# Padded spacing for the high-half weight tiles of the FFN up-projection in the raw-Bass trunk kernel

A Trainium2 kernel in raw Bass, reviewed for correctness before it was run.

## The reference

~~~python
import jax, jax.numpy as jnp
from jax import lax
import numpy as np
D_MODEL = 1024
BATCH = 1
SEQ = 256
DEPTH = 4
N_MIXERS = 3
N_SB = (DEPTH + 2) // 3
N_ML = (DEPTH + 1) // 3
N_MLA = DEPTH // 3
BLOCK_Q = 128
EPS = 1e-6
SB_HEADS = 16
SB_HEAD_DIM = D_MODEL // SB_HEADS
ML_HEADS = 8
ML_V_DIM = D_MODEL // ML_HEADS
ML_QK_DIM = ML_V_DIM // 2
ML_CHUNK = 64
ML_CONV = 4
ML_QK_COLS = 2 * ML_HEADS * ML_QK_DIM
ML_IN_COLS = ML_QK_COLS + 2 * D_MODEL + 2 * ML_HEADS
MLA_HEADS = 16
MLA_NOPE = 64
MLA_ROPE = 32
MLA_V = 64
MLA_Q_RANK = 384
MLA_KV_RANK = 256
MLA_IN_COLS = MLA_Q_RANK + MLA_KV_RANK + MLA_ROPE
ROPE_THETA = 10000.0
D_FF = 2816
kernel_name = 'interleaved_sb_mlstm_mla_macaron'
def rmsnorm(x, g):
    xf = x.astype(jnp.float32)
    y = xf * lax.rsqrt(jnp.mean(xf * xf, axis=-1, keepdims=True) + EPS)
    return (y * g.astype(jnp.float32)).astype(x.dtype)
def swiglu(x, wi, wo):
    gate, up = jnp.split(x @ wi, 2, axis=-1)
    return (jax.nn.silu(gate) * up) @ wo
def sweep_query_blocks(block_fn, q):
    B, H, S, d = q.shape
    nb = S // BLOCK_Q
    qb = q.reshape(B, H, nb, BLOCK_Q, d).transpose(2, 0, 1, 3, 4)
    starts = jnp.arange(nb, dtype=jnp.int32) * BLOCK_Q
    out = lax.map(lambda a: block_fn(a[0], a[1]), (qb, starts))
    return out.transpose(1, 2, 0, 3, 4).reshape(B, H, S, out.shape[-1])
def stick_breaking_attention(x, w_in, w_out):
    B, S, _ = x.shape
    q, k, v = jnp.split(x @ w_in, 3, axis=-1)
    to_heads = lambda t: t.reshape(B, S, SB_HEADS, SB_HEAD_DIM).transpose(0, 2, 1, 3)
    q, k, v = to_heads(q), to_heads(k), to_heads(v)
    scale = SB_HEAD_DIM ** -0.5
    key_pos = jnp.arange(S, dtype=jnp.int32)
    def block(qb, start):
        z = jnp.einsum('bhqd,bhkd->bhqk', qb, k, preferred_element_type=jnp.float32) * scale
        q_pos = start + jnp.arange(BLOCK_Q, dtype=jnp.int32)
        strict = key_pos[None, :] < q_pos[:, None]
        log_beta = jax.nn.log_sigmoid(z)
        log_fail = jnp.where(strict, jax.nn.log_sigmoid(-z), 0.0)
        between = lax.cumsum(log_fail, axis=3, reverse=True) - log_fail
        w = jnp.where(strict, jnp.exp(log_beta + between), 0.0)
        return jnp.einsum('bhqk,bhkd->bhqd', w.astype(v.dtype), v)
    o = sweep_query_blocks(block, q)
    return o.transpose(0, 2, 1, 3).reshape(B, S, D_MODEL) @ w_out
def causal_depthwise_conv(x, w):
    K, C = w.shape
    return lax.conv_general_dilated(x, w[:, None, :].astype(x.dtype), window_strides=(1,),
                                    padding=[(K - 1, 0)],
                                    dimension_numbers=('NWC', 'WIO', 'NWC'),
                                    feature_group_count=C)
def mlstm(x, w_in, conv_w, b_igate, b_fgate, head_gain, w_out):
    B, S, _ = x.shape
    H, dk, dv, L = ML_HEADS, ML_QK_DIM, ML_V_DIM, ML_CHUNK
    f32 = jnp.float32
    p = x @ w_in
    qk, v, o_pre, gates = jnp.split(p, [ML_QK_COLS, ML_QK_COLS + D_MODEL, ML_QK_COLS + 2 * D_MODEL], axis=-1)
    qk = jax.nn.silu(causal_depthwise_conv(qk, conv_w))
    q, k = jnp.split(qk, 2, axis=-1)
    i_pre, f_pre = jnp.split(gates, 2, axis=-1)
    log_i = (i_pre + b_igate).astype(f32)
    log_f = jax.nn.log_sigmoid((f_pre + b_fgate).astype(f32))
    nc = S // L
    def chunks(t, d):
        return t.astype(f32).reshape(B, nc, L, H, d).transpose(1, 0, 3, 2, 4)
    qc = chunks(q * (dk ** -0.5), dk)
    kc = chunks(k, dk)
    vc = chunks(v, dv)
    lic = log_i.reshape(B, nc, L, H).transpose(1, 0, 3, 2)
    lfc = log_f.reshape(B, nc, L, H).transpose(1, 0, 3, 2)
    causal = jnp.tril(jnp.ones((L, L), dtype=bool))
    def step(carry, inp):
        C, n, m = carry
        qb, kb, vb, li, lf = inp
        b = jnp.cumsum(lf, axis=-1)
        dmat = jnp.where(causal, b[..., :, None] - b[..., None, :] + li[..., None, :], -jnp.inf)
        inter = b + m[..., None]
        m_t = jnp.maximum(jnp.max(dmat, axis=-1), inter)
        wt = jnp.exp(dmat - m_t[..., None])
        a = jnp.exp(inter - m_t)
        s = jnp.einsum('bhtd,bhsd->bhts', qb, kb) * wt
        num = jnp.einsum('bhts,bhsv->bhtv', s, vb) + a[..., None] * jnp.einsum('bhtd,bhdv->bhtv', qb, C)
        den = jnp.sum(s, axis=-1) + a * jnp.einsum('bhtd,bhd->bht', qb, n)
        h = num / jnp.maximum(jnp.abs(den), jnp.exp(-m_t))[..., None]
        b_last = b[..., -1]
        g = b_last[..., None] - b + li
        m_new = jnp.maximum(b_last + m, jnp.max(g, axis=-1))
        decay = jnp.exp(b_last + m - m_new)
        wk = jnp.exp(g - m_new[..., None])
        C_new = decay[..., None, None] * C + jnp.einsum('bhs,bhsd,bhsv->bhdv', wk, kb, vb)
        n_new = decay[..., None] * n + jnp.einsum('bhs,bhsd->bhd', wk, kb)
        return (C_new, n_new, m_new), h
    init = (jnp.zeros((B, H, dk, dv), f32), jnp.zeros((B, H, dk), f32), jnp.zeros((B, H), f32))
    _, hs = lax.scan(step, init, (qc, kc, vc, lic, lfc))
    h = hs.transpose(1, 0, 3, 2, 4).reshape(B, S, H, dv)
    h = rmsnorm(h, head_gain).reshape(B, S, D_MODEL).astype(x.dtype)
    return (jax.nn.sigmoid(o_pre) * h) @ w_out
def apply_rope(t, positions):
    half = t.shape[-1] // 2
    inv = ROPE_THETA ** (-jnp.arange(half, dtype=jnp.float32) / half)
    ang = positions.astype(jnp.float32)[:, :, None, None] * inv
    cos, sin = jnp.cos(ang), jnp.sin(ang)
    t1, t2 = jnp.split(t.astype(jnp.float32), 2, axis=-1)
    return jnp.concatenate([t1 * cos - t2 * sin, t1 * sin + t2 * cos], axis=-1).astype(t.dtype)
def mla(x, positions, w_in, g_q, w_uq, g_kv, w_ukv, w_out):
    B, S, _ = x.shape
    H = MLA_HEADS
    c_q, c_kv, k_r = jnp.split(x @ w_in, [MLA_Q_RANK, MLA_Q_RANK + MLA_KV_RANK], axis=-1)
    qh = (rmsnorm(c_q, g_q) @ w_uq).reshape(B, S, H, MLA_NOPE + MLA_ROPE)
    q_nope, q_rope = jnp.split(qh, [MLA_NOPE], axis=-1)
    q = jnp.concatenate([q_nope, apply_rope(q_rope, positions)], axis=-1)
    kvh = (rmsnorm(c_kv, g_kv) @ w_ukv).reshape(B, S, H, MLA_NOPE + MLA_V)
    k_nope, v = jnp.split(kvh, [MLA_NOPE], axis=-1)
    k_rope = apply_rope(k_r[:, :, None, :], positions)
    k = jnp.concatenate([k_nope, jnp.broadcast_to(k_rope, (B, S, H, MLA_ROPE))], axis=-1)
    q, k, v = (t.transpose(0, 2, 1, 3) for t in (q, k, v))
    scale = (MLA_NOPE + MLA_ROPE) ** -0.5
    key_pos = jnp.arange(S, dtype=jnp.int32)
    def block(qb, start):
        s = jnp.einsum('bhqd,bhkd->bhqk', qb, k, preferred_element_type=jnp.float32) * scale
        q_pos = start + jnp.arange(BLOCK_Q, dtype=jnp.int32)
        s = jnp.where(key_pos[None, :] <= q_pos[:, None], s, -jnp.inf)
        p = jax.nn.softmax(s, axis=-1)
        return jnp.einsum('bhqk,bhkd->bhqd', p.astype(v.dtype), v)
    o = sweep_query_blocks(block, q)
    return o.transpose(0, 2, 1, 3).reshape(B, S, H * MLA_V) @ w_out
def setup_inputs(seed: int = 0) -> dict:
    key = jax.random.key(seed)
    ks = iter(jax.random.split(key, 32))
    D = D_MODEL
    def w(shape, fan_in):
        return jax.random.normal(next(ks), shape, jnp.float32) * (fan_in ** -0.5)
    def gain(shape):
        return 1.0 + 0.01 * jax.random.normal(next(ks), shape, jnp.float32)
    x = jax.random.normal(next(ks), (BATCH, SEQ, D), jnp.float32)
    positions = jnp.broadcast_to(jnp.arange(SEQ, dtype=jnp.int32)[None, :], (BATCH, SEQ))
    return {
        'x': x,
        'positions': positions,
        'ln_ffn1': gain((DEPTH, D)),
        'ffn1_wi': w((DEPTH, D, 2 * D_FF), D),
        'ffn1_wo': w((DEPTH, D_FF, D), D_FF),
        'ln_mix': gain((DEPTH, D)),
        'ln_ffn2': gain((DEPTH, D)),
        'ffn2_wi': w((DEPTH, D, 2 * D_FF), D),
        'ffn2_wo': w((DEPTH, D_FF, D), D_FF),
        'sb_w_in': w((N_SB, D, 3 * D), D),
        'sb_w_out': w((N_SB, D, D), D),
        'ml_w_in': w((N_ML, D, ML_IN_COLS), D),
        'ml_conv_w': w((N_ML, ML_CONV, ML_QK_COLS), ML_CONV),
        'ml_b_igate': 0.1 * jax.random.normal(next(ks), (N_ML, ML_HEADS), jnp.float32),
        'ml_b_fgate': jnp.linspace(3.0, 6.0, ML_HEADS, dtype=jnp.float32)[None, :]
                      + 0.1 * jax.random.normal(next(ks), (N_ML, ML_HEADS), jnp.float32),
        'ml_head_gain': gain((N_ML, ML_HEADS, ML_V_DIM)),
        'ml_w_out': w((N_ML, D, D), D),
        'mla_w_in': w((N_MLA, D, MLA_IN_COLS), D),
        'mla_g_q': gain((N_MLA, MLA_Q_RANK)),
        'mla_w_uq': w((N_MLA, MLA_Q_RANK, MLA_HEADS * (MLA_NOPE + MLA_ROPE)), MLA_Q_RANK),
        'mla_g_kv': gain((N_MLA, MLA_KV_RANK)),
        'mla_w_ukv': w((N_MLA, MLA_KV_RANK, MLA_HEADS * (MLA_NOPE + MLA_V)), MLA_KV_RANK),
        'mla_w_out': w((N_MLA, MLA_HEADS * MLA_V, D), MLA_HEADS * MLA_V),
        'ln_final': gain((D,)),
    }
def reference(x, positions, ln_ffn1, ffn1_wi, ffn1_wo, ln_mix, ln_ffn2, ffn2_wi, ffn2_wo,
              sb_w_in, sb_w_out,
              ml_w_in, ml_conv_w, ml_b_igate, ml_b_fgate, ml_head_gain, ml_w_out,
              mla_w_in, mla_g_q, mla_w_uq, mla_g_kv, mla_w_ukv, mla_w_out,
              ln_final):
    h = x
    for i in range(DEPTH):
        h = h + 0.5 * swiglu(rmsnorm(h, ln_ffn1[i]), ffn1_wi[i], ffn1_wo[i])
        u = rmsnorm(h, ln_mix[i])
        j = i // N_MIXERS
        kind = i % N_MIXERS
        if kind == 0:
            mix = stick_breaking_attention(u, sb_w_in[j], sb_w_out[j])
        elif kind == 1:
            mix = mlstm(u, ml_w_in[j], ml_conv_w[j], ml_b_igate[j], ml_b_fgate[j],
                        ml_head_gain[j], ml_w_out[j])
        else:
            mix = mla(u, positions, mla_w_in[j], mla_g_q[j], mla_w_uq[j], mla_g_kv[j],
                      mla_w_ukv[j], mla_w_out[j])
        h = h + mix
        h = h + 0.5 * swiglu(rmsnorm(h, ln_ffn2[i]), ffn2_wi[i], ffn2_wo[i])
    return rmsnorm(h, ln_final)
_drawn_inputs = setup_inputs
def setup_inputs(seed=0):
    import zlib
    import numpy as np
    out = dict(_drawn_inputs(seed))
    spreads = {}
    factors = {'ln_ffn1': 6.359,
     'ln_mix': 4.24,
     'ln_ffn2': 7.535,
     'ml_b_igate': 64.0,
     'ml_head_gain': 64.0,
     'mla_g_q': 31.171,
     'mla_g_kv': 29.129,
     'ln_final': 31.772}
    for name, (base, spread) in spreads.items():
        noise = np.random.default_rng([zlib.crc32(name.encode()), seed]).standard_normal(out[name].shape)
        drawn = base * np.exp(spread * noise) if base else spread * noise
        out[name] = __import__('jax').numpy.asarray(drawn.astype(out[name].dtype))
    for name, factor in factors.items():
        out[name] = (out[name] * factor).astype(out[name].dtype)
    return out
~~~

## The kernel before

This version passed the check below.

Parts that the change does not touch are left out, as marked.

~~~python
import math
from contextlib import ExitStack
import concourse.bass as bass
from concourse import mybir
F32 = mybir.dt.float32
F32R = mybir.dt.float32r
BF16 = mybir.dt.bfloat16
I32 = mybir.dt.int32
ACT = mybir.ActivationFunctionType
ALU = mybir.AluOpType
AX = mybir.AxisListType.X
P = 128
SEQ = 256
TT = SEQ // P
D = 1024
KD = D // P
NCOL = 512
HALVES = D // NCOL
EPS = 1e-6
DEPTH = 4
D_FF = 2816
FC = 256
CHUNKS = D_FF // FC
RING = 3
PCOLS = 2048
SHIFT, STEP = 16, 32
MIX_COLS = 15680
NEG = -1e30
SB_HEADS = 16
SB_SCALE = 64 ** -0.5
ML_HEADS = 8
ML_SCALE = 64 ** -0.5
MLA_HEADS = 16
NOPE, ROPE, VD = 64, 32, 64
QK = NOPE + ROPE
HALF = ROPE // 2
Q_RANK, KV_RANK = 384, 256
MLA_IN = Q_RANK + KV_RANK + ROPE
MLA_SCALE = QK ** -0.5
ROPE_THETA = 10000.0
TWO_PI = 6.283185307179586
TWO_PI_PARTS = (6.28125, 0.0019350051879882812, 3.019916050561733e-07)
ROUND = 1.5 * 2.0 ** 23
SIN_MAX = 3.1415925
GROUP = 4
ROW_KINDS = ('sb', 'ffn')
KT0, KT1 = (0, NCOL, 2 * NCOL, 2 * NCOL + 256), (256, NCOL + 256, 384, NCOL + 384)
GROUPS = [(t, nh) for nh in range(HALVES) for t in range(TT)]
FILL_BANK = {"ffn": (0, 1, 2, 3), None: (0, 1, 2, 7)}
UP = ((0, 1), (4, 5))
OWN = 1000
LAST_GROUPS = (0, 2, 1, 3)
GAIN_FFN1, GAIN_MIX, GAIN_FFN2 = 0, DEPTH * KD, 2 * DEPTH * KD
GAIN_Q, GAIN_KV, GAIN_HEAD, CONV_W = 0, 3, 5, 13
N_GAINS_1 = 3 * DEPTH * KD
N_GAINS_2 = CONV_W + 4 * KD
def halves(n):
    return (0, n // 2), (n // 2, n)
class Sub:
    pass
class Piece:
    def __init__(self, tiles, cols, gain, sources, views=None, at=0, step=0, hi_at=0, hi_step=0):
        self.tiles, self.cols, self.gain, self.sources, self.views = tiles, cols, gain, sources, views
        self.at, self.step = at, step
        self.hi_at, self.hi_step = hi_at, hi_step
    def lo(self, k):
        return slice(self.at + k * (self.cols + self.step), self.at + k * (self.cols + self.step) + self.cols)
    def hi(self, k):
        return slice(self.hi_at + k * (self.cols + self.hi_step), self.hi_at + k * (self.cols + self.hi_step) + self.cols)
def rope_twice(raw, hi, lo):
    a = raw[:, 0:3 * GROUP * QK].rearrange("p (n d) -> p n d", d=QK)
    b, c = (v[:, 0:3 * NCOL].rearrange("p (n d) -> p n d", d=P) for v in (hi, lo))
    return [(a[:, :, 0:QK], b[:, :, 0:QK], c[:, :, 0:QK]), (a[:, :, NOPE:QK], b[:, :, QK:P], c[:, :, QK:P])]
def keys_first(raw, hi, lo):
    a = raw[:, 0:2 * NCOL].rearrange("p (k h d) -> p k h d", k=2, h=GROUP)
    b, c = (v[:, 0:2 * NCOL].rearrange("p (k s h d) -> p k s h d", k=2, s=2, h=GROUP) for v in (hi, lo))
    return [(a[:, :, :, s * NOPE:(s + 1) * NOPE], b[:, :, s, :, :], c[:, :, s, :, :]) for s in range(2)]
def rows_piece(w, k0, tiles, c0, cols, gain, views=None, moved=False):
    v = w.rearrange("(k p) n -> p k n", p=P)
    if tiles > 1:
        cut = [(a, b, 0, cols) for a, b in ((0, tiles // 2), (tiles // 2, tiles))]
    else:
        cut = [(0, 1, a, b) for a, b in halves(cols)]
    return Piece(tiles, cols, gain,
                 [(a, b, ca, cb, v[:, k0 + a:k0 + b, c0 + ca:c0 + cb]) for a, b, ca, cb in cut], views,
                 *((SHIFT, STEP, SHIFT, STEP) if moved else ()))
def up_piece(wi, c, part, gain):
    v = wi.rearrange("(k p) (s n) -> p k s n", p=P, s=2)
    return Piece(4, 2 * FC, gain,
                 [(0, 4, s * FC, (s + 1) * FC, v[:, 4 * part:4 * part + 4, s, bass.ds(c * FC, FC)])
                  for s in range(2)], at=SHIFT, step=STEP)
def down_piece(wo, c):
    return Piece(2, D, None,
                 [(j, j + 1, 0, D, wo[bass.ds(c * FC + j * P, P), :].rearrange("(k p) n -> p k n", k=1))
                  for j in range(2)])
def trunk(nc, x, positions, ln_ffn1, ffn1_wi, ffn1_wo, ln_mix, ln_ffn2, ffn2_wi, ffn2_wo,
          sb_w_in, sb_w_out, ml_w_in, ml_conv_w, ml_b_igate, ml_b_fgate, ml_head_gain, ml_w_out,
          mla_w_in, mla_g_q, mla_w_uq, mla_g_kv, mla_w_ukv, mla_w_out, ln_final, out):
    ctx = ExitStack()
    with ctx:
        def sb(name, shape, dt=F32):
            return ctx.enter_context(nc.sbuf_tensor(name, shape, dt))
        def sem(name):
            return ctx.enter_context(nc.semaphore(name))
        raw = sb("raw", [P, RING, PCOLS])
        whi = sb("whi", [P, RING, PCOLS + P], F32R)
        wlo = sb("wlo", [P, RING, PCOLS + P], F32R)
        h = sb("h", [P, TT, D])
        xT = sb("xT", [P, KD, 2, SEQ], F32R)
        xT_hi, xT_lo = xT[:, :, 0, :], xT[:, :, 1, :]
        hid = sb("hid", [P, 2, SEQ])
        silu = sb("silu", [P, 2, SEQ])
        low = sb("low", [P, 2, 2, SEQ])
        tri_work = low[:, 0, :, 0:P]
        gate_in_T = sb("gate_in_T", [P, 2, SEQ])
        hidT_hi = sb("hidT_hi", [P, FC // P, SEQ], F32R)
        hidT_lo = sb("hidT_lo", [P, FC // P, SEQ], F32R)
        y = sb("y", [P, TT, D])
        gains1 = sb("gains1", [P, N_GAINS_1])
        gains2 = sb("gains2", [P, N_GAINS_2])
        ident = sb("ident", [P, P])
        ident_b = sb("ident_b", [P, P], BF16)
        neg_tri = sb("neg_tri", [P, P], F32R)
        neg_ones = sb("neg_ones", [P, P], F32R)
        sp_hi = sb("sp_hi", [P, 3 * NCOL], F32R)
        sp_lo = sb("sp_lo", [P, 3 * NCOL], F32R)
        ones = sb("ones", [P, P])
        diag = sb("diag", [P, TT, P])
        rows = sb("rows", [P, SEQ])
        mask = sb("mask", [P, 6, NCOL], BF16)
        minus_half = sb("minus_half", [P, 16])
        gate_bias = sb("gate_bias", [ML_HEADS, 2])
        ssq = sb("ssq", [P, TT])
        mean_sq = sb("mean_sq", [P, TT])
        rstd = sb("rstd", [P, TT])
        pos_i = sb("pos_i", [P, TT], I32)
        mix = sb("mix", [P, MIX_COLS])
        lw_dram = nc.dram_tensor("lw_dram", (ML_HEADS, SEQ), F32).ap()
        psum = ctx.enter_context(nc.psum_tensor("psum", [P, 8, NCOL], F32))
        def carve(start, *dims):
            n = 1
            for d in dims:
                n *= d
            assert start + n <= MIX_COLS, (start, n)
            v = mix[:, start:start + n]
            if len(dims) == 2:
                v = v.rearrange("p (a b) -> p a b", a=dims[0])
            if len(dims) == 3:
                v = v.rearrange("p (a b c) -> p a b c", a=dims[0], b=dims[1])
            return v, start + n
        stage, at0 = carve(0, TT, NCOL)
        qT, at = carve(at0, KD, SEQ)
        kT, at = carve(at, KD, SEQ)
        v_sb, at = carve(at, TT, D)
        sb_e, at = carve(at, 4, 3 * NCOL)
        mqT, at = carve(at0, 4, SEQ)
        mkT, at = carve(at, 4, SEQ)
        mv, at = carve(at, TT, ML_HEADS, P + 1)
        mo, at = carve(at, TT, D)
        g_rows, at = carve(at, 9, SEQ)
        g_i, g_f, g_t, g_F, g_a, g_em, g_one, g_min = (g_rows[0:ML_HEADS, j, :] for j in range(8))
# ... lines 162 to 368 left out
        n_pieces = pieces
        for n, s in enumerate(s for s in subs if s.kind in ("ml", "mla")):
            s.pads = n + 1
        def gain_col(g):
            return gains2[:, g - OWN:g - OWN + 1] if g >= OWN else gains1[:, g:g + 1]
        def ffn_piece(s, role, c):
            if role == "C":
                return down_piece(s.wo, c)
            part = "AB".index(role)
            return up_piece(s.wi, c, part, s.gain + 4 * part)
        def piece_at(n):
            s = [s for s in subs if s.piece0 <= n][-1]
            if s.kind != "ffn":
                return static[n]
            m = n - s.piece0
            if m < 2:
                return ffn_piece(s, "AB"[m], 0)
            if m == s.n_pieces - 1:
                return ffn_piece(s, "C", CHUNKS - 1)
            c, r = (m + 1) // 3, (m + 1) % 3
            return ffn_piece(s, "ABC"[r], c if r < 2 else c - 1)
        def load(sp, p, m, c=0):
            slot = m % RING
            if not isinstance(c, int) or m + 3 * c >= RING:
                sp.wait_ge(lo_ready, m + 3 * c - (RING - 1))
            for a, b, ca, cb, src in p.sources:
                dst = raw[:, slot, 0:p.tiles * p.cols].rearrange("p (k n) -> p k n", k=p.tiles)[:, a:b, ca:cb]
                sp.dma_start(dst, src).then_inc(raw_loaded[slot], 16)
        def convert_act(act, p, m, c=0):
            slot = m % RING
            act.wait_ge(raw_loaded[slot], 32 * (m // RING + (slot > 0)) + 32 * c)
            if not isinstance(c, int) or m + 3 * c >= RING:
                act.wait_ge(piece_used, m + 3 * c - (RING - 1))
            if p.views:
                for a, hi, lo in p.views(*(v[:, slot, :] for v in (raw, whi, wlo))):
                    last = act.activation(hi, a, ACT.Copy)
                last.then_inc(hi_ready, 1)
                return
            if p.gain is None:
                w = p.tiles * p.cols
                act.activation(whi[:, slot, 0:w], raw[:, slot, 0:w], ACT.Copy).then_inc(hi_ready, 1)
                return
            for k in range(p.tiles):
                r = slice(k * p.cols, (k + 1) * p.cols)
                last = act.activation(whi[:, slot, p.hi(k)], raw[:, slot, r], ACT.Copy, scale=gain_col(p.gain + k))
            last.then_inc(hi_ready, 1)
        def convert_dve(dve, p, m, c=0):
            slot = m % RING
            dve.wait_ge(hi_ready, m + 3 * c + 1)
            hi = whi[:, slot, :].bitcast(F32)
            if p.views:
                for a, high, lo in p.views(*(v[:, slot, :] for v in (raw, whi, wlo))):
                    last = dve.tensor_tensor(lo, a, high.bitcast(F32), ALU.subtract)
                last.then_inc(lo_ready, 1)
                return
            if p.gain is None:
                w = p.tiles * p.cols
                dve.tensor_tensor(wlo[:, slot, p.at:p.at + w], raw[:, slot, 0:w], hi[:, 0:w], ALU.subtract).then_inc(lo_ready, 1)
                return
            for k in range(p.tiles):
                r = slice(k * p.cols, (k + 1) * p.cols)
                last = dve.scalar_tensor_tensor(wlo[:, slot, p.lo(k)], raw[:, slot, r], gain_col(p.gain + k), hi[:, p.hi(k)],
                                                op0=ALU.mult, op1=ALU.subtract)
            last.then_inc(lo_ready, 1)
        def first_act(act, tiles):
            p = piece_at(0)
            for k in tiles:
                if k % 2 == 0:
                    act.wait_ge(first_loaded[k // 2], 32)
                r = slice(k * p.cols, (k + 1) * p.cols)
                act.activation(whi[:, 0, r], raw[:, 0, r], ACT.Copy,
                               scale=gain_col(p.gain + k)).then_inc(first_hi if k < p.tiles - 1 else hi_ready, 1)
        def first_dve(dve, tiles):
            p = piece_at(0)
            for k in tiles:
                dve.wait_ge(*((first_hi, k + 1) if k < p.tiles - 1 else (hi_ready, 1)))
                r = slice(k * p.cols, (k + 1) * p.cols)
                dve.scalar_tensor_tensor(wlo[:, 0, p.lo(k)], raw[:, 0, r],
                                         gain_col(p.gain + k),
                                         whi[:, 0, r].bitcast(F32),
                                         op0=ALU.mult, op1=ALU.subtract).then_inc(lo_ready if k == p.tiles - 1 else first_lo, 1)
        def first_wait(pe, k):
            pe.wait_ge(*((first_hi, k + 1) if k < piece_at(0).tiles - 1 else (hi_ready, 1)))
        def converts(eng, convert, *positions):
            for n in positions:
                if n < n_pieces:
                    convert(eng, piece_at(n), n)
        def passes(pe, dst, xh, xl, slot, cols, first, last):
            for n, (a, b) in enumerate(((xh, whi), (xh, wlo), (xl, whi))):
                m = pe.matmul(dst, a, b[:, slot, cols], start=first and n == 0, stop=last and n == 2)
            return m
        def project(pe, slot, t, bank, k0, tiles, cols, first, last):
            for k in range(tiles):
                m = passes(pe, psum[:, bank, 0:cols], xT_hi[:, k0 + k, t * P:(t + 1) * P],
                           xT_lo[:, k0 + k, t * P:(t + 1) * P], slot, slice(k * cols, (k + 1) * cols),
                           first and k == 0, last and k == tiles - 1)
            return m
        def out_group(pe, slot, g, xh, xl, k0, first, last):
            t, nh = GROUPS[g]
            for k in range(2):
                m = passes(pe, psum[:, g, :], xh[:, k0 + k, t * P:(t + 1) * P], xl[:, k0 + k, t * P:(t + 1) * P],
                           slot, slice(k * D + nh * NCOL, k * D + (nh + 1) * NCOL), first and k == 0, last and k == 1)
            return m
        def split_act(act, q, src, dst_hi):
            act.wait_ge(tr_done, q + 1)
            act.activation(dst_hi, src, ACT.Copy).then_inc(tr_hi, 1)
        def split_dve(dve, q, src, dst_hi, dst_lo):
            dve.wait_ge(tr_hi, q + 1)
            dve.tensor_tensor(dst_lo, src, dst_hi.bitcast(F32), ALU.subtract).then_inc(tr_read, 1)
        def fill_pe(pe, src, bank, t, nh):
            for j in range(4):
                m = pe.transpose(psum[:, bank, j * P:(j + 1) * P],
                                 src[:, t, nh * NCOL + j * P:nh * NCOL + (j + 1) * P], ident[:, :])
            m.then_inc(tr_done, 1)
        def fill_split(eng, q, bank, t, k0):
            src = psum[:, bank, :].rearrange("p (j n) -> p j n", j=4)
            hi, lo = (v[:, k0:k0 + 4, t * P:(t + 1) * P] for v in (xT_hi, xT_lo))
            if eng is nc.scalar:
                split_act(eng, q, src, hi)
            else:
                split_dve(eng, q, src, hi, lo)
        def norm_fill0(j):
            return 0 if j == 0 else subs[j - 1].norm_fill0
        def fill_bank(j, g):
            return FILL_BANK["ffn" if subs[j].kind == "ffn" else None][g]
        def norm_fill(pe, j, g):
            if j:
                pe.wait_ge(h_done, 4 * (j - 1) + g + 1)
            else:
                pe.wait_ge(x_loaded[g // 2], 16 * TT)
            fill_pe(pe, h, fill_bank(j, g), *GROUPS[g])
        def norm_split(eng, j, g):
            t, nh = GROUPS[g]
            fill_split(eng, norm_fill0(j) + g, fill_bank(j, g), t, 4 * nh)
        def norm_act(act, j):
            for g in range(4):
                norm_split(act, j, g)
                if g == 2 and j and subs[j].kind == "ml":
                    converts(act, convert_act, subs[j].piece0 + 2)
                if j == 0 and g % 2:
                    first_act(act, (g - 1, g))
# ... lines 510 to 531 left out
                    cols = slice(nh * NCOL, (nh + 1) * NCOL)
                    residual(g)
                    dve.wait_ge(h_done, 4 * (j - 1) + LAST_GROUPS.index(g) + 1)
                    dve.tensor_tensor(y[:, t, cols], h[:, t, cols], gain_row[:, cols], ALU.mult).then_inc(gained, 1)
                return
            if j:
                residual(0)
                residual(1)
                residual(2)
            norm_split(dve, j, 0)
            norm_split(dve, j, 1)
            if j:
                residual(3)
                norm_split(dve, j, 2)
                converts(dve, convert_dve, subs[j].piece0 + 1)
                norm_split(dve, j, 3)
            else:
                first_dve(dve, (0, 1))
                norm_split(dve, j, 2)
                norm_split(dve, j, 3)
                first_dve(dve, (2, 3))
                converts(dve, convert_dve, 1)
        def first_piece(pe, j):
            s, q = subs[j], norm_fill0(j)
            p = piece_at(s.piece0)
            slot = s.piece0 % RING
            norm_fill(pe, j, 2)
            if j:
                pe.wait_ge(lo_ready, s.piece0 + 1)
            else:
                norm_fill(pe, j, 3)
            if s.kind != "ffn" and s.kind != "ml":
                pe.wait_ge(tr_read, q + 2)
                m = turned_half(pe, s, 0, 0, 0)
                norm_fill(pe, j, 3)
                m = turned_half(pe, s, 0, 0, 1)
            elif s.kind == "ffn":
                pe.wait_ge(tr_read, q + 2)
                up_both(pe, slot, 0, 0, None if j else lambda k: first_wait(pe, k))
                if j:
                    norm_fill(pe, j, 3)
                up_both(pe, slot, 0, 1)
                up_both(pe, slot, 0, 2)
                up_both(pe, slot, 0, 3)
                if not j:
                    pe.wait_ge(lo_ready, 1)
                for blk in range(4):
                    m = up_rest(pe, slot, 0, blk)
            else:
                for t in range(TT):
                    if t:
                        norm_fill(pe, j, 3)
                    pe.wait_ge(tr_read, q + t + 1)
                    m = project(pe, slot, t, UP[0][t], 0, p.tiles, p.cols, True, False)
            m.then_inc(piece_used, 1)
        def last_piece(pe, s, n, xh, xl, k0):
            j = s.index + 1
            pe.wait_ge(lo_ready, n + 1)
            for g in range(4) if j < len(subs) else LAST_GROUPS:
                m = out_group(pe, n % RING, g, xh, xl, k0, False, True)
                m.then_inc(acc_done if g < 3 else piece_used, 1)
                if g == 2 and j < len(subs):
                    norm_fill(pe, j, 0)
                    norm_fill(pe, j, 1)
            if j < len(subs):
                first_piece(pe, j)
        def up_both(pe, slot, part, blk, ready=None):
            for k in range(4):
                if ready:
                    ready(k)
                i = pe.matmul(psum[:, 4 + blk, :], whi[:, slot, k * 2 * FC + blk * P:k * 2 * FC + (blk + 1) * P],
                              xT[:, 4 * part + k, :, :].rearrange("p a n -> p (a n)"),
                              start=part == 0 and k == 0, stop=part == 1 and k == 3, skip_group_check=True)
            return i
        def up_rest(pe, slot, part, blk):
            for k in range(4):
                i = pe.matmul(psum[:, 4 + blk, 0:SEQ], wlo[:, slot, SHIFT + k * (2 * FC + STEP) + blk * P:SHIFT + k * (2 * FC + STEP) + (blk + 1) * P],
                              xT_hi[:, 4 * part + k, :], start=False, stop=False, skip_group_check=True)
            return i
        def ffn_pe(pe, s):
            n0, b0, c0 = s.piece0, s.block0, CHUNKS * s.ffn
            def up(m, c, part, between=None):
                pe.wait_ge(lo_ready, m + 3 * c + 1)
                if part == 0:
                    for blk in range(4):
                        if blk % 2 == 0:
                            pe.wait_ge(proj_read, 2 * b0 - 1 + blk // 2 + 2 * c)
                        up_both(pe, m % RING, 0, blk)
                    for blk in range(4):
                        i = up_rest(pe, m % RING, 0, blk)
                else:
                    for blk in range(4):
                        up_rest(pe, m % RING, 1, blk)
                    for blk in range(4):
                        i = up_both(pe, m % RING, 1, blk)
                        if blk == 1:
                            i.then_inc(proj_done, 1)
                            if between:
                                between()
                i.then_inc(piece_used, 1)
            def chunk(c):
                up(n0 - 1, c, 0)
                up(n0, c, 1)
                m = n0 + 1
                pe.wait_ge(lo_ready, m + 3 * c + 1)
                pe.wait_ge(hid_lo_done, c0 + c)
                for g in range(4):
                    i = out_group(pe, m % RING, g, hidT_hi, hidT_lo, 0, isinstance(c, int) and c == 1, False)
                i.then_inc(piece_used, 1)
            pe.wait_ge(tr_read, norm_fill0(s.index) + 4)
            up(n0 + 1, 0, 1, lambda: rows_pe(pe, s, 0))
            chunk(1)
            with pe.Fori(2, CHUNKS - 1) as c:
                chunk(c)
            chunk(CHUNKS - 1)
            pe.wait_ge(hid_lo_done, c0 + CHUNKS)
            last_piece(pe, s, n0 + 3 * CHUNKS - 1, xT_hi, xT_lo, 6)
        def hidT(last):
            return (xT_hi[:, 6:8, :], xT_lo[:, 6:8, :]) if last else (hidT_hi[:, 0:2, :], hidT_lo[:, 0:2, :])
        def ffn_act(act, s):
            n0, b0, c0 = s.piece0, s.block0, CHUNKS * s.ffn
            def gate_low(c):
                act.wait_ge(proj_done, b0 + 1 + c)
                act.activation(low[:, 0, :, :], psum[:, 4:6, SEQ:2 * SEQ], ACT.Copy).then_inc(low_done, 1)
            def up_low(c):
                act.wait_ge(piece_used, n0 + 2 if isinstance(c, int) and c == 0 else n0 + 1 + 3 * c)
                act.activation(low[:, 1, :, :], psum[:, 6:8, SEQ:2 * SEQ], ACT.Copy).then_inc(low_done, 1)
            def gate(c):
                act.wait_ge(scaled_done, c0 + 1 + c)
                act.activation(silu[:, :, :], gate_in_T[:, :, :], ACT.Silu).then_inc(silu_done, 1)
            def hid_high(c, last=False):
                if not last:
                    act.wait_ge(piece_used, n0 + 2 + 3 * c)
                act.wait_ge(hid_done, c0 + 1 + c)
                act.activation(hidT(last)[0], hid[:, :, :], ACT.Copy).then_inc(hid_hi_done, 1)
            def chunk(c, last=False):
                hid_high(c - 1)
                convert_act(act, ffn_piece(s, "C", c - 1), n0 + 1, c)
                if last:
                    converts(act, convert_act, n0 + 3 * CHUNKS - 1)
                else:
# ... lines 673 to 693 left out
        def ffn_dve(dve, s):
# ... lines 695 to 710 left out
            def hid_low(c, last=False):
                hi, lo = hidT(last)
                dve.wait_ge(hid_hi_done, c0 + 1 + c)
                dve.tensor_tensor(lo, hid[:, :, :], hi.bitcast(F32), ALU.subtract).then_inc(hid_lo_done, 1)
            def chunk(c, last=False):
                hid_low(c - 1)
# ... lines 717 to 743 left out
        def rows_act(act, s, bank):
            act.wait_ge(rows_done, s.rows0 + 1)
            act.activation(rows[:, :], psum[:, bank, 0:SEQ], ACT.Copy).then_inc(rows_ready, 1)
        def pair(b):
            return UP[1 if b else 0]
# ... lines 749 to 781 left out
        def y_split(eng, s, g, bank):
            hi, lo = (v[:, 2 * g:2 * g + 2, :] for v in (xT_hi, xT_lo))
            src = psum[:, bank, :].rearrange("p (k n) -> p k n", k=2)
            if eng is nc.scalar:
                split_act(eng, s.norm_fill0 - 4 + g, src, hi)
            else:
                split_dve(eng, s.norm_fill0 - 4 + g, src, hi, lo)
        def out_piece(pe, s, a, between={}):
            pe.wait_ge(tr_read, s.norm_fill0 - 4 + a + 1)
# ... lines 791 to 829 left out
        SB_Z, SB_AV, SB_PAIR = (0, 5, 0, 5), (0, 1, 5, 6), (4, 3)
        def turned_half(pe, s, b, n, side):
            m, k0 = s.piece0 + n, 4 * (n % 2)
            for blk in range(2):
                dst = psum[:, SB_PAIR[side], blk * SEQ:(blk + 1) * SEQ]
                for a, (w, v) in enumerate(((wlo, xT_hi), (whi, xT_hi), (whi, xT_lo))):
                    for k in range(4):
                        c = SHIFT + k * (NCOL + STEP) + (2 * side + blk) * P
                        i = pe.matmul(dst, w[:, m % RING, c:c + P], v[:, k0 + k, :],
                                      start=k0 + k == 0 and a == 0 and blk == 0, stop=k0 + k == KD - 1 and a == 2,
                                      skip_group_check=True)
            return i
# ... lines 842 to 935 left out
        def sb_act(act, s, link):
# ... lines 937 to 944 left out
            def softplus_high(g):
                act.wait_ge(sp_done, 4 * s.inst + g + 1)
                if g:
                    act.wait_ge(r_done, 4 * s.inst + g)
                act.activation(sp_hi[:, :], sb_e[:, g, :], ACT.Copy).then_inc(sp_hi_done, 1)
            def weights(g):
                act.wait_ge(r_done, 4 * s.inst + g + 1)
# ... lines 952 to 1061 left out
        ML_NUM = (6, 7, 3)
# ... lines 1063 to 1065 left out
        def ml_pe(pe, s):
# ... lines 1067 to 1069 left out
            def gates():
                m = s.piece0 + 1
                pe.wait_ge(lo_ready, m + 1)
                for k in range(KD):
                    cols = slice(k * 2 * ML_HEADS, (k + 1) * 2 * ML_HEADS)
                    for n, (w, v) in enumerate(((whi, xT_hi), (wlo, xT_hi), (whi, xT_lo))):
                        i = pe.matmul(psum[0:2 * ML_HEADS, 3, 0:SEQ], w[:, m % RING, cols], v[:, k, :],
                                      start=k == 0 and n == 0, stop=k == KD - 1 and n == 2)
# ... lines 1078 to 1150 left out
        def ml_act(act, s, link):
            def conv(n):
                converts(act, convert_act, s.piece0 + n)
            def copies(part):
                for t in range(TT):
                    act.wait_ge(plain_T, s.plain0 + 2 * part + t + 1)
                    act.activation(conv_in[part][:, :, 3 + t * P:3 + (t + 1) * P],
                                   psum[:, 6 + t, :].rearrange("p (j n) -> p j n", j=4), ACT.Copy).then_inc(plain_read, 1)
            def exps(g):
                act.wait_ge(lw_spread[g], 16 * GROUP)
# ... lines 1161 to 1368 left out
        LT_SC, LT_AV, LT_Q, LT_K, LT_V = (0, 0, 4, 4), (3, 7, 7, 7), (4, 7), (6, 6, 6, 4), (5, 5, 5, 7)
        LT_PIECE_Q, LT_PIECE_KV = (3, 4, 7, 8), (5, 6, 9, 10)
        def lt_pe(pe, s):
# ... lines 1372 to 1376 left out
            def latents_1():
                pe.wait_ge(lo_ready, n0 + 3)
                for c, width, dst in ((P, ROPE, psum[0:ROPE, 2, SEQ:2 * SEQ]), (0, P, psum[:, LT_V[0], 0:SEQ])):
                    for k in range(KD):
                        w0 = k * (MLA_IN - NCOL) + c
                        for n, (w, v) in enumerate(((whi, xT_hi), (wlo, xT_hi), (whi, xT_lo))):
                            i = pe.matmul(dst, w[:, (n0 + 2) % RING, w0:w0 + width], v[:, k, :], start=k == 0 and n == 0, stop=k == KD - 1 and n == 2,
                                          skip_group_check=True)
# ... lines 1385 to 1410 left out
            def turned_block(dst, slot, w0, k0, tiles, start):
                for k in range(tiles):
                    for a, (w, v) in enumerate(((whi, c_hi), (wlo, c_hi), (whi, c_lo))):
                        i = pe.matmul(dst, w[:, slot, k * NCOL + w0:k * NCOL + w0 + P], v[:, k0 + k, :],
                                      start=start and k == 0 and a == 0, stop=k == tiles - 1 and a == 2, skip_group_check=True)
# ... lines 1416 to 1427 left out
            def keys_values(g):
# ... lines 1429 to 1442 left out
                for t in range(TT):
                    for k in range(2):
                        for a, (v, w) in enumerate(((c_hi, whi), (c_hi, wlo), (c_lo, whi))):
                            i = pe.matmul(psum[:, LT_V[g], t * SEQ:(t + 1) * SEQ], v[:, 3 + k, t * P:(t + 1) * P],
                                          w[:, m % RING, k * NCOL + SEQ:(k + 1) * NCOL],
# ... lines 1448 to 1475 left out
            def transposes_p(g):
                for part, places in enumerate((((0, 0, SEQ), (1, P, SEQ)), ((2, 2 * NCOL, P),))):
                    pe.wait_ge(pn_done, 2 * g + part + 1)
                    for n, start, step in places:
                        for hh in range(GROUP):
                            c = start + hh * step
                            i = pe.transpose(psum[:, LT_SC[g] + n, hh * P:(hh + 1) * P], l_px[:, c:c + P], ident[:, :])
                    i.then_inc(pT_done, 1)
# ... lines 1484 to 1527 left out
        def lt_act(act, s, link):
# ... lines 1529 to 1531 left out
            def c_q_high(k0, k1, bank):
                for k in range(k0, k1):
                    i = act.activation(c_hi[:, k, :], psum[:, bank, (k - k0) * SEQ:(k - k0 + 1) * SEQ], ACT.Copy,
                                       scale=gain_col(OWN + GAIN_Q + k))
                i.then_inc(c_hi_done, 1)
# ... lines 1537 to 1539 left out
            def tables():
                act.wait_ge(table_T, 1)
                act.activation(table_q, psum[:, 0, 0:SEQ], ACT.Copy).then_inc(table_read, 1)
                act.activation(table_k[0:ROPE], psum[0:ROPE, 1, :].rearrange("p (a n) -> p a n", a=2),
                               ACT.Copy).then_inc(table_read, 1)
            def k_rope_copy():
                act.wait_ge(k_rope_done, 1)
                act.activation(k_rope[NOPE:P, :], psum[NOPE:P, 2, 0:SEQ], ACT.Copy).then_inc(k_rope_read, 1)
                act.wait_ge(k_rope_read, 1)
                for n, (h0, h1) in enumerate(((0, GROUP), (GROUP, MLA_HEADS))):
# ... lines 1550 to 1552 left out
            def row_copy():
                act.wait_ge(kv_row_done, 1)
                act.activation(kv_row, psum[:, LT_K[0], 0:SEQ], ACT.Copy).then_inc(kv_row_ready, 1)
            def c_kv_high():
                act.wait_ge(c_kv_done, 1)
                act.activation(c_hi[:, 3:5, :], c_kv, ACT.Copy).then_inc(c_hi_done, 1)
            def keys(g):
                act.wait_ge(lk_done, g + 1)
                for odd in range(2):
                    i = act.activation(lkT[0:NOPE, GROUP * g + odd:GROUP * (g + 1):2, :],
                                       psum[NOPE * odd:NOPE * (odd + 1), LT_K[g], :].rearrange("p (a n) -> p a n", a=2), ACT.Copy)
                i.then_inc(lk_read, 1)
            def exps(g, part):
# ... lines 1566 to 1574 left out
            def copy_p(g):
                turned = l_pT[:, 0:2 * NCOL].rearrange("p (h t n) -> p h t n", h=GROUP, t=TT)
                for part in range(2):
# ... lines 1578 to 1580 left out
                    src = psum[:, LT_SC[g] + 2 * part, :].rearrange("p (h n) -> p h n", h=GROUP)
                    i = act.activation(turned[:, :, 1 - part, :], src, ACT.Copy)
                    if part == 0:
                        i = act.activation(l_pT[:, 2 * NCOL:3 * NCOL], psum[:, LT_SC[g] + 1, :], ACT.Copy)
                    i.then_inc(pT_read, 1)
            conv(2)
# ... lines 1587 to 1797 left out
        MIXERS = {"sb": {"pe": sb_pe, "act": sb_act, "dve": sb_dve},
# ... lines 1799 to 1802 left out
        def _(sp):
# ... lines 1804 to 1806 left out
            first = piece_at(0)
            first_raw = raw[:, 0, 0:first.tiles * first.cols].rearrange("p (k s n) -> p k s n", k=first.tiles, s=2)
            first_w = subs[0].wi.rearrange("(k p) (s n) -> p k s n", p=P, s=2)
            for k in range(first.tiles):
                sp.dma_start(first_raw[:, k, :, :], first_w[:, k, :, 0:FC]).then_inc(first_loaded[k // 2], 16)
            for s in subs:
                end = s.piece0 + s.n_pieces
# ... lines 1814 to 1828 left out
        def _(pool):
# ... lines 1830 to 1846 left out
            link(pool.memset(mask[:, :, :], 0.0))
            for m, (base, mult, step) in enumerate(((0, -1, 1), (1, -1, 1), (1, 1, -1))):
                blocks4 = mask[:, 2 * m + 1, :].rearrange("p (a n) -> p a n", a=4)
                blocks2 = mask[:, 2 * m, :].rearrange("p (a b n) -> p a b n", a=2, b=2)
                for view in ([blocks4] if m == 0 else [blocks4, blocks2[:, :, 1, :]] if m == 2 else
                             [blocks4[:, 0:1, :], blocks4[:, 2:4, :], blocks2[:, :, 0, :]]):
                    last = pool.affine_select(out=view, in_=view, compare_op=ALU.is_gt, fill=NEG, base=base,
                                              pattern=[[0, view.shape[1]], [step, P]], channel_multiplier=mult)
            last.then_inc(const_done, 1)
            for j in range(len(subs)):
# ... lines 1857 to 1879 left out
        def _(act):
# ... lines 1881 to 1913 left out
            def last_scale(t, nh):
                cols = slice(nh * NCOL, (nh + 1) * NCOL)
                act.wait_ge(rstd_done, TT * len(subs) + t + 1)
                act.wait_ge(gained, 2 * t + nh + 1)
                act.activation(y[:, t, cols], y[:, t, cols], ACT.Copy, scale=rstd[:, t:t + 1]).then_inc(final_act, 1)
            last_square(0)
            last_square(1)
# ... lines 1921 to 1971 left out
NAMES = ["x", "positions", "ln_ffn1", "ffn1_wi", "ffn1_wo", "ln_mix", "ln_ffn2", "ffn2_wi", "ffn2_wo",
         "sb_w_in", "sb_w_out", "ml_w_in", "ml_conv_w", "ml_b_igate", "ml_b_fgate", "ml_head_gain", "ml_w_out",
         "mla_w_in", "mla_g_q", "mla_w_uq", "mla_g_kv", "mla_w_ukv", "mla_w_out", "ln_final"]
def kernel(**inputs):
# ... lines 1976 to 1980 left out
    for name in NAMES:
        a = np.ascontiguousarray(inputs[name])
        arrays[f"in_{name}"] = a
        args.append(nc.dram_tensor(f"in_{name}", a.shape, mybir.dt.from_np(a.dtype), kind="ExternalInput").ap())
    args.append(nc.dram_tensor("out_0", (1, SEQ, D), F32, kind="ExternalOutput").ap())
# ... lines 1986 to 1989 left out
~~~

## The change

Each FFN up-projection piece holds four contraction tiles of 512 weight columns, split into a high part in `whi` and a low part in `wlo`. The low part is already stored with a 32-column gap between tiles. This version gives the high part the same gap through `hi_step=STEP`, so its tiles start 544 columns apart. The ScalarE conversion of the first piece and the `up_both` matmuls are moved to the new addresses, while the arithmetic stays the same.

~~~diff
--- before.py
+++ after.py
@@ -87,9 +87,9 @@
 def up_piece(wi, c, part, gain):
     v = wi.rearrange("(k p) (s n) -> p k s n", p=P, s=2)
     return Piece(4, 2 * FC, gain,
                  [(0, 4, s * FC, (s + 1) * FC, v[:, 4 * part:4 * part + 4, s, bass.ds(c * FC, FC)])
-                  for s in range(2)], at=SHIFT, step=STEP)
+                  for s in range(2)], at=SHIFT, step=STEP, hi_step=STEP)
 def down_piece(wo, c):
     return Piece(2, D, None,
                  [(j, j + 1, 0, D, wo[bass.ds(c * FC + j * P, P), :].rearrange("(k p) n -> p k n", k=1))
                   for j in range(2)])
@@ -435,9 +435,9 @@
             for k in tiles:
                 if k % 2 == 0:
                     act.wait_ge(first_loaded[k // 2], 32)
                 r = slice(k * p.cols, (k + 1) * p.cols)
-                act.activation(whi[:, 0, r], raw[:, 0, r], ACT.Copy,
+                act.activation(whi[:, 0, p.hi(k)], raw[:, 0, r], ACT.Copy,
                                scale=gain_col(p.gain + k)).then_inc(first_hi if k < p.tiles - 1 else hi_ready, 1)
         def first_dve(dve, tiles):
             p = piece_at(0)
             for k in tiles:
@@ -598,9 +598,9 @@
         def up_both(pe, slot, part, blk, ready=None):
             for k in range(4):
                 if ready:
                     ready(k)
-                i = pe.matmul(psum[:, 4 + blk, :], whi[:, slot, k * 2 * FC + blk * P:k * 2 * FC + (blk + 1) * P],
+                i = pe.matmul(psum[:, 4 + blk, :], whi[:, slot, k * (2 * FC + STEP) + blk * P:k * (2 * FC + STEP) + (blk + 1) * P],
                               xT[:, 4 * part + k, :, :].rearrange("p a n -> p (a n)"),
                               start=part == 0 and k == 0, stop=part == 1 and k == 3, skip_group_check=True)
             return i
         def up_rest(pe, slot, part, blk):
~~~

## The check

The check is the build for the chip, then a run in the instruction-level simulator with its race detector on. The run must end, and the outputs must be finite and agree with the reference within bounds. The ways it can end:

A. it passes
B. a data race: two accesses to the same memory (SBUF, PSUM or DRAM) that nothing orders, a PSUM bank conflict among them
C. a semaphore race: a wait that different increments can meet, or an increment or clear that is not ordered with a wait and can change what the wait sees
D. deadlock or hang: instructions wait on each other for ever, whether the build finds the cycle, the simulator stops, or the run times out
E. NaN or inf turns up in an output or on the way
F. wrong values: finite, but they differ from the reference by more than the check allows
G. a read of memory that was never written or still holds another tile's data, or an access out of bounds
H. the build refuses the kernel: no space, an operand or instruction that the hardware rules do not allow, or a check of the builder such as low-precision accumulation
I. the chip stops the program with an error

## The review, before the run

The change is one of addresses, so every reader and writer of `whi` for an up piece has to agree on them. With `cols` 512 and `hi_step` 32, `p.hi(k)` gives 0:512, 544:1056, 1088:1600 and 1632:2144. No conversion of an up piece writes the gaps 512:544, 1056:1088 and 1600:1632.

**Bounds.** A row of `whi` is `PCOLS + P` = 2176 columns, so 2144 fits. The last slice in `up_both` (k=3, blk=3) is 2016:2144, which is inside tile 3. The low side ends at 16 + 3·544 + 512 = 2160, unchanged.

**Steady-state writer.** `convert_act` writes `whi[:, slot, p.hi(k)]`, so it follows the new step without an edit. Safe.

**Steady-state reader.** `convert_dve` reads `hi[:, p.hi(k)]` and writes `p.lo(k)`. Safe.

**PE readers.** `up_both` uses `k * (2 * FC + STEP) + blk * P`, which matches `p.hi`. `up_rest` reads only `wlo`, with its old layout. `out_group` reads down pieces, whose `p.gain is None` branch still writes 0:w. Safe.

**First piece, writer.** Piece 0 does not go through `convert_act`. `first_act` now writes `whi[:, 0, p.hi(k)]`, as it should.

**First piece, VectorE reader.** `first_dve` is not in the diff beyond context lines. It still computes `r = slice(k * p.cols, (k + 1) * p.cols)` and reads `whi[:, 0, r].bitcast(F32)`. This place deserves the least trust:

- k=0 reads 0:512, which equals `p.hi(0)`. Correct.
- k=1 reads 512:1024. Columns 512:544 are a gap, and 544:1024 hold columns 0..479 of tile 1, shifted by 32.
- k=2 reads 1024:1536. That is the tail of tile 1, the gap 1056:1088, then tile 2 shifted by 64.
- k=3 reads 1536:2048. That is the tail of tile 2, the gap 1600:1632, then tile 3 shifted by 96.

Piece 0 is the first use of ring slot 0. No earlier piece has written it, and no visible line clears `whi`. The simulator therefore holds NaN in the gaps.

`scalar_tensor_tensor` computes `raw*gain - whi`, so `wlo` gets NaN in gate columns 0..31 of tile 1, 32..63 of tile 2 and 64..95 of tile 3. The other columns of those tiles get a full-size difference of unrelated weights in place of a rounding remainder.

`up_rest(pe, slot, 0, 0)` multiplies by those columns, so hidden features 0..95 of chunk 0 become NaN in bank 4. The SiLU and the down projection carry them to every element of `h`. If the gaps happened to be finite, the shifted subtraction alone would still give wrong values.

**Ordering.** The misread is not a race. VectorE waits `first_hi` at k+1 for k<3 and `hi_ready` at 1 for k=3, so the ScalarE writes of tiles 0..k are complete. The next writer of slot 0 waits on `piece_used`, which follows `up_rest`, which follows `pe.wait_ge(lo_ready, 1)`.

**Semaphores.** Increment counts are untouched: three `first_hi` and one `hi_ready`, three `first_lo` and one `lo_ready`. No new wait appears, so neither deadlock nor a semaphore race follows.

**PSUM.** Banks, start and stop flags and output widths are unchanged. The 512-column fp32 output of `up_both` still fills exactly one bank.

**Build rules.** The fp32r slices start at multiples of four bytes and have the same shapes as before. Nothing for the build to refuse.

The remaining doubt is which symptom is reported. The cause is a read of unwritten columns, but the simulator represents those as NaN, so the first visible sign should be a NaN at the VectorE subtraction for k=1 or just after it.

A 2%, B 1%, C 0.5%, D 0.5%, E 52%, F 8%, G 35%, H 0.5%, I 0.5%

Forecast: E

## The result

The version read memory that it had not written, or went out of bounds.

~~~text
RuntimeError: Attempt to read data for sbuf tensor whi (id: 7) accessed memory that's partially uninitialized
~~~

## The repair

A later version passed the same check. Against the failing version:

~~~diff
--- before.py
+++ after.py
@@ -439,19 +439,19 @@
                 act.activation(whi[:, 0, p.hi(k)], raw[:, 0, r], ACT.Copy,
                                scale=gain_col(p.gain + k)).then_inc(first_hi if k < p.tiles - 1 else hi_ready, 1)
         def first_dve(dve, tiles):
             p = piece_at(0)
             for k in tiles:
                 dve.wait_ge(*((first_hi, k + 1) if k < p.tiles - 1 else (hi_ready, 1)))
                 r = slice(k * p.cols, (k + 1) * p.cols)
                 dve.scalar_tensor_tensor(wlo[:, 0, p.lo(k)], raw[:, 0, r],
                                          gain_col(p.gain + k),
-                                         whi[:, 0, r].bitcast(F32),
+                                         whi[:, 0, p.hi(k)].bitcast(F32),
                                          op0=ALU.mult, op1=ALU.subtract).then_inc(lo_ready if k == p.tiles - 1 else first_lo, 1)
         def first_wait(pe, k):
             pe.wait_ge(*((first_hi, k + 1) if k < piece_at(0).tiles - 1 else (hi_ready, 1)))
         def converts(eng, convert, *positions):
             for n in positions:
                 if n < n_pieces:
                     convert(eng, piece_at(n), n)
         def passes(pe, dst, xh, xl, slot, cols, first, last):
             for n, (a, b) in enumerate(((xh, whi), (xh, wlo), (xl, whi))):
~~~

## Why

The change gives the high half of an up piece a spacing of its own: `hi_step=STEP` makes `p.hi(k)` start at k·544, where it used to start at k·512. `first_act` was moved to the new addresses and now writes `whi[:, 0, p.hi(k)]`. `first_dve`, the other hand-written conversion of piece 0, still reads its subtrahend from `whi[:, 0, r].bitcast(F32)`, with `r = slice(k * p.cols, (k + 1) * p.cols)`.

Before the change `hi_at` and `hi_step` were both 0 for this piece. `r` and `p.hi(k)` were then the same slice, so one name served both `raw` and `whi`. After it, `raw` is still dense and `whi` is not.

In slot 0 the ScalarE writes cover 0:512, 544:1056, 1088:1600 and 1632:2144. The VectorE read for k=0 is 0:512, all written. For k=1 it is 512:1024. Columns 512:544 are a gap that no shown line has written by then, and 544:1024 are written. Piece 0 is the first use of ring slot 0, so no earlier piece left data in the gap.

A read with 32 unwritten columns and 480 written ones is what "accessed memory that's partially uninitialized" describes, and `whi` is the tensor the message names. The wait on `first_hi` at k+1 is sound: the ScalarE write had finished, at other addresses.

The repair replaces `whi[:, 0, r].bitcast(F32)` with `whi[:, 0, p.hi(k)].bitcast(F32)`. VectorE then reads exactly the columns ScalarE wrote. This cures the fault rather than silencing the check. Clearing the gaps with zeros would have removed the message, but tiles 1 to 3 would still be subtracted at offsets of 32, 64 and 96 columns (not run). The repaired version passed the same check, and this is the only line in which it differs.

The rest of the change has no part in the failure. `convert_act` and `convert_dve` already used `p.hi(k)`, and the new address in `up_both` agrees with it. `raw[:, 0, r]` is right to stay dense.

The message names no instruction, engine or columns. That the read for k=1 came first is a deduction from the shown addresses, and the repair confirms the line but not the trip. How far the outputs would have been off with finite gaps is not settled.

## On a chip

By the code it would do harm on a chip too: for tiles 1 to 3 of piece 0, `wlo` would hold a scaled weight minus a different column's high part, or minus whatever bytes lay in the gap, and `up_rest` would add that into PSUM without any wait failing. This rests on the addresses in the code; what the gap columns hold on a chip is not shown, and no chip run is shown.

## The review in hindsight

The review found the cause and the line: it set the slices of `first_dve` against `p.hi(k)` for every k and showed that k=1 reads the gap 512:544. What decided it was following `first_dve`, of which the diff showed only the opening lines, as context, and not the read itself.

It chose E, with G second at 35%. The step that went wrong is "The cause is a read of unwritten columns, but the simulator represents those as NaN, so the first visible sign should be a NaN at the VectorE subtraction". This assumed that the read would go through and that only its result would be examined. The run stopped at the read of `whi` itself, before any value had to appear in an output. By the review's own account the first event was a read of never-written memory, which is what G names; the NaN in `wlo` would only have been its consequence.

## What to carry to other kernels

When the layout of a buffer gains padding, list every writer and reader of that buffer, special first-trip copies of a general routine included, and compare their slices with numbers for each index. Look for a slice name that serves two buffers: it stays right only while both have the same start and the same spacing. If a VectorE read falls into SBUF padding that nothing has written, as here, expect the simulator to stop at that read, before a NaN reaches an output.
